# A change to a kernel

A Trainium2 kernel in raw Bass. Each change is traced through the code before it is run; then its result is given, and at the end why.

## The inputs

From the reference program:

~~~python
D_MODEL = 2048
BATCH = 1
SEQ = 256
DEPTH = 1
DEC_BATCH = 8
DEC_SEQ = 1
PAST_LEN = 2048
PAGE_SIZE = 128
POOL_WIDTH = D_MODEL // 2
POOL_WINDOWS = (2, 4, 8, 16)
N_POOL_GROUPS = len(POOL_WINDOWS)
POOL_GROUP = POOL_WIDTH // N_POOL_GROUPS
POOL_HIST = max(POOL_WINDOWS) - 1
CONV_WIDTH = D_MODEL // 2
CONV_K = 3
CONV_HIST = CONV_K - 1
D_FF = 4 * D_MODEL
IN_WIDTH = POOL_WIDTH + 3 * CONV_WIDTH + 2 * D_MODEL
N_ADA = 6
ALPHA = (2 * DEPTH) ** 0.25
BETA = (8 * DEPTH) ** -0.25
LN_EPS = 1e-5
kernel_name = "gated_pool_shortconv_deepnorm_adaln_step"
_drawn_inputs = setup_inputs
def setup_inputs(seed: int = 0) -> dict:
    key = jax.random.key(seed)
    ks = jax.random.split(key, 32)
    f32 = jnp.float32
    def nrm(k, shape, s):
        return jax.random.normal(k, shape, f32) * s
    d = {}
    d["x_prompt"] = nrm(ks[0], (BATCH, SEQ, D_MODEL), 1.0)
    d["x_sample"] = nrm(ks[1], (DEC_BATCH, DEC_SEQ, D_MODEL), 1.0)
    d["state_pool"] = nrm(ks[2], (DEPTH, DEC_BATCH, POOL_HIST, POOL_WIDTH), 1.0)
    d["state_conv"] = nrm(ks[3], (DEPTH, DEC_BATCH, CONV_HIST, CONV_WIDTH), 1.0)
    d["c_prompt"] = nrm(ks[4], (BATCH, D_MODEL), 1.0)
    d["c_sample"] = nrm(ks[5], (DEC_BATCH, D_MODEL), 1.0)
    d["w_ada"] = nrm(ks[6], (DEPTH, D_MODEL, N_ADA * D_MODEL), 0.3 * D_MODEL ** -0.5)
    d["b_ada"] = nrm(ks[7], (DEPTH, N_ADA * D_MODEL), 0.02)
    d["w_in"] = nrm(ks[8], (DEPTH, D_MODEL, IN_WIDTH), D_MODEL ** -0.5)
    d["pool_grp_w"] = nrm(ks[9], (DEPTH, N_POOL_GROUPS, POOL_GROUP, POOL_GROUP), POOL_GROUP ** -0.5)
    d["pool_scale"] = 1.0 + nrm(ks[10], (DEPTH, POOL_WIDTH), 0.1)
    d["conv_w"] = nrm(ks[11], (DEPTH, CONV_K, CONV_WIDTH), CONV_K ** -0.5)
    d["w_pool_up"] = nrm(ks[12], (DEPTH, POOL_WIDTH, D_MODEL), POOL_WIDTH ** -0.5)
    d["w_conv_up"] = nrm(ks[13], (DEPTH, CONV_WIDTH, D_MODEL), CONV_WIDTH ** -0.5)
    d["w_o"] = nrm(ks[14], (DEPTH, D_MODEL, D_MODEL), BETA * D_MODEL ** -0.5)
    d["ln1_g"] = 1.0 + nrm(ks[15], (DEPTH, D_MODEL), 0.05)
    d["ln1_b"] = nrm(ks[16], (DEPTH, D_MODEL), 0.02)
    d["w_ff1"] = nrm(ks[17], (DEPTH, D_MODEL, D_FF), D_MODEL ** -0.5)
    d["b_ff1"] = nrm(ks[18], (DEPTH, D_FF), 0.02)
    d["w_ff2"] = nrm(ks[19], (DEPTH, D_FF, D_MODEL), BETA * D_FF ** -0.5)
    d["b_ff2"] = nrm(ks[20], (DEPTH, D_MODEL), 0.02)
    d["ln2_g"] = 1.0 + nrm(ks[21], (DEPTH, D_MODEL), 0.05)
    d["ln2_b"] = nrm(ks[22], (DEPTH, D_MODEL), 0.02)
    return d
def setup_inputs(seed=0):
    import zlib
    import numpy as np
    out = dict(_drawn_inputs(seed))
    spreads = {}
    factors = {'pool_scale': 7.652, 'ln1_b': 2.88, 'b_ff1': 8.0, 'b_ff2': 8.0, 'ln2_b': 2.831}
    for name, (base, spread) in spreads.items():
        noise = np.random.default_rng([zlib.crc32(name.encode()), seed]).standard_normal(out[name].shape)
        drawn = base * np.exp(spread * noise) if base else spread * noise
        out[name] = __import__('jax').numpy.asarray(drawn.astype(out[name].dtype))
    for name, factor in factors.items():
        out[name] = (out[name] * factor).astype(out[name].dtype)
    return out
~~~

## The kernel

This version passes the check below. Parts that the changes do not touch are left out, as marked.

~~~python
from contextlib import ExitStack
import concourse.bass as bass
from concourse import mybir
F32 = mybir.dt.float32
F32R = mybir.dt.float32r
ALU = mybir.AluOpType
ACT = mybir.ActivationFunctionType
ds = bass.ds
P = 128
D = 2048
PROMPT = 256
NS = 8
TOK = PROMPT + NS
SEQS = 1 + NS
NT = D // P
# ... lines 16 to 23 left out
KC = 4
UC = 512
MT = UC // P
# ... lines 27 to 29 left out
BANKS = 4
AR = 2
ADA_UNITS = D // P // KC
GW = 512
PAIRS = 4
HU = 7
HW = 2 * UC
# ... lines 37 to 59 left out
X_FIRST = 2
V_PS, S_PS = 192, 336
SH1, SC1, GA1, SH2, SC2, GA2 = (NT * i for i in range(6))
SECTIONS = (GA1, SH2, SC2, GA2)
BLOCK = 32
C_AT = SEQS
GAP_ADA = 12
GAP_HELD = 5
GAP_FIRST, GAP_NEXT = 2, (5, 3, 2)
U2_ALL = KC + 3
LN_D = 3 + MT
C_ID, C_SEL = 0, 128
C_FIX = C_SEL + GROUP * SEQS
C_HIST = C_FIX + 64
C_ALL = C_HIST + 4 * NS
POOL_HI, POOL_LO, WIN, CONV_HI, MIX_LO = 0, 8, 16, 16, 24
Z, XC, BC, CC = 0, 8, 16, 24
MIX_HI, H_LO = 16, 16
V_AT = 32
def build_layer(nc, a, o):
    with ExitStack() as ctx:
        def sb(name, shape, dt=F32):
            return ctx.enter_context(nc.sbuf_tensor(name, shape, dt))
# ... lines 83 to 86 left out
        def sem(name):
            return ctx.enter_context(nc.semaphore(name))
# ... lines 89 to 96 left out
        Uf = sb("Uf", [P, 2 * NT, TOK])
        U = overlay("U", [P, 2 * NT, TOK], F32R, at_u)
# ... lines 99 to 102 left out
        PB = sb("PB", [P, 2 * NT, TOK])
        H = overlay("H", [P, 2 * NT, TOK], F32R, at_p)
# ... lines 105 to 108 left out
        ada = sb("ada", [P, 6 * NT, SEQS])
        at_c = here()
        c_t = sb("c_t", [P, NT, C_AT + 32])
        at_row = here()
        ada_row = sb("ada_row", [P, UC])
        cst = sb("cst", [P, C_ALL])
# ... lines 115 to 119 left out
        ident = cst[:, C_ID:C_ID + P]
# ... lines 121 to 131 left out
        first_ada = [[eight_tiles(PB, 8 * u) for u in range(ADA_UNITS)],
# ... lines 133 to 153 left out
        banks = ctx.enter_context(nc.psum_tensor("main", [P, BANKS, 512], F32))
        bank = [banks[:, i, :] for i in range(BANKS)]
        ps_ada = ctx.enter_context(nc.psum_tensor("ps_ada", [P, 512], F32))
        ps_adat = ctx.enter_context(nc.psum_tensor("ps_adat", [P, 512], F32))
        ps_a = ctx.enter_context(nc.psum_tensor("ps_a", [P, 512], F32))
        ps_b = ctx.enter_context(nc.psum_tensor("ps_b", [P, 512], F32))
        raw_landed = [sem(f"raw_landed{i}") for i in range(RAW)]
        ada_landed = [sem(f"ada_landed{i}") for i in range(AR)]
        quad_landed = [sem(f"quad_landed{i}") for i in range(AR)]
        first_landed = [sem(f"first_landed{i}") for i in range(2 * ADA_UNITS)]
        gap_landed = [sem(f"gap_landed{i}") for i in range(GAP_ADA)]
        c_landed, x_landed, rest_landed, vec_landed, hist_landed = (
            sem("c_landed"), sem("x_landed"), sem("rest_landed"), sem("vec_landed"), sem("hist_landed"))
        hi_ready = sem("hi_ready")
# ... lines 168 to 176 stand in the diff
        psum_free = sem("psum_free")
        ada_used = sem("ada_used")
        row_copied = sem("row_copied")
        adat_ready = sem("adat_ready")
        ada_ready = sem("ada_ready")
        section_ready = sem("section_ready")
        c_t_psum, c_t_ready = sem("c_t_psum"), sem("c_t_ready")
        vec_psum, vec_ready = sem("vec_psum"), sem("vec_ready")
        hist_psum, hist_copied, hist_ready = sem("hist_psum"), sem("hist_copied"), sem("hist_ready")
        more_vec_landed, more_x_landed = sem("more_vec_landed"), sem("more_x_landed")
        x_psum, x_ready = sem("x_psum"), sem("x_ready")
        zeroed = sem("zeroed")
        u_ready = sem("u_ready")
# ... lines 190 to 222 left out
        w_half = a["w_in"][0].rearrange("(h c p) n -> h p c n", c=2, p=P)
# ... lines 224 to 231 left out
        ps_scale = bank[2]
# ... lines 233 to 264 left out
        def _(sp):
            def load_main(s, n, src, size=US):
                sp.wait_ge(unit_split, slot_free(n))
                chunks = size // src.shape[-1]
                dst = raw[:, s, 0:size].rearrange("p (c n) -> p c n", c=chunks)
                sp.dma_start(dst, src).then_inc(raw_landed[s], 16)
            def load_ada(b, u, col):
                s = u % AR
                sp.wait_ge(ada_used, slot_free(ADA_UNITS * (b - 2) + u))
                sp.dma_start(ada_u[:, s], w_ada[u][:, :, ds(col, UC)]).then_inc(ada_landed[s], 16)
# ... lines 275 to 277 left out
            def load_quad(q, i, units):
                b, n0, spare = q * 4 + i, q * 16, 40 - q * 16
                for u in units:
                    if u < AR:
                        sp.wait_ge(ada_used, slot_free(ADA_UNITS * (b - 2) + u))
                        dst, landing = ada_raw[:, u, :], ada_landed[u]
                    else:
                        sp.wait_ge(part_done, done(n0 - 1))
                        sp.wait_ge(ada_used, slot_free(ADA_UNITS * (b - 2) + u - AR))
                        dst = quad_slot(spare, u - AR)
                        landing = quad_landed[u - AR]
                    if i < 2:
                        col = ((SH1, SC1)[i] + q * 4 + 4) * P
                        sp.dma_start(by_chunk(dst), w_ada[u][:, :, col:col + UC]).then_inc(landing, 16)
                    else:
                        k = (q - 1) * 8 + (i - 2) * 4 + u
                        sp.dma_start(dst, section_rows(k, GA1)).then_inc(landing, 16)
# ... lines 295 to 297 left out
            def load_section_pair(b, j, k0, section):
                for u in range(j + 1 - AR, j + 1):
                    s = u % AR
                    sp.wait_ge(ada_used, slot_free(ADA_UNITS * (b - 2) + u))
                    sp.dma_start(ada_raw[:, s, :], section_rows(k0 + u, section)).then_inc(ada_landed[s], 16)
            def load_first(b, u):
                for h, tile in enumerate((SH1, SC1)):
                    col = (tile + 2 * b) * P
                    sp.dma_start(first_ada[b][u][:, :, h * 2 * P:(h + 1) * 2 * P],
                                 w_ada[u][:, :, col:col + 2 * P]).then_inc(first_landed[ADA_UNITS * b + u], 16)
            def load_in(n):
                if n < 2 * HU:
                    load_main(n % RAW, n, w_half[n // HU][:, :, half_cols(n)])
                else:
                    load_main(n % RAW, n, w_in[0][:, :, n * UC:(n + 1) * UC])
            sp.dma_start(raw[0:SEQS - NS, 3, :], a["c_prompt"]).then_inc(c_landed, 16)
            sp.dma_start(raw[SEQS - NS:SEQS, 3, :], a["c_sample"]).then_inc(c_landed, 16)
            xp = a["x_prompt"][0].rearrange("(t p) n -> t p n", p=P)
            first = raw[:, 0, :].rearrange("p (c n) -> p c n", c=2)
            for h, tile, landing in ((1, SC1, scale_landed), (0, SH1, first_landed)):
# ... lines 318 to 324 stand in the diff
            load_in(1)
            load_in(2)
            sp.wait_ge(c_t_psum, 1)
            for u in range(ADA_UNITS - 1):
                load_first(1, u)
                load_in(3 + u)
            load_first(1, ADA_UNITS - 1)
            load_pair(2, 1, (SH1 + 4) * P)
            load_in(6)
            load_in(7)
            for t in range(2):
                sp.dma_start(x_rows[:, t, UC:D], xp[t][:, UC:D]).then_inc(rest_landed, 16)
# ... lines 337 to 376 left out
            def load_gap(k):
                if k in gap_after:
                    sp.wait_ge(ada_used, gap_used(gap_after[k]))
                elif k < 2:
                    sp.wait_ge(ada_used, gap_used(-1))
                elif k < GAP_HELD:
                    sp.wait_ge(part_done, done(U_WO - 1))
                else:
                    sp.wait_ge(part_done, done(U_FF - 1))
                sp.dma_start(gap_slot[k], section_rows(ADA_UNITS + k, GA2)).then_inc(gap_landed[k], 16)
# ... lines 387 to 424 left out
            for k, (t, c) in enumerate(y_part):
                cols = slice(c * UC, (c + 1) * UC)
# ... lines 427 to 432 left out
        def _(pool):
# ... lines 434 to 463 left out
            for g, s in enumerate(sums):
                two = slice(2 * g, 2 * g + 2)
# ... lines 466 to 469 left out
            for g, s in enumerate(sums):
                two = slice(2 * g, 2 * g + 2)
# ... lines 472 to 516 left out
            pool.wait_ge(ada_used, section_used(3))
# ... lines 518 to 524 left out
            pool.wait_ge(part_done, done(U_FF + 3 * 32 + 15))
# ... lines 526 to 528 left out
            for c in range(4):
                cols = slice(c * UC, (c + 1) * UC)
# ... lines 531 to 550 left out
        def _(act):
            def hi_part(s, nth, n, size=US):
                act.wait_ge(raw_landed[s], landed(nth))
                act.wait_ge(part_done, split_slot_free(n))
                nc.scalar.activation(w_hi[:, s % HL, 0:size], raw[:, s, 0:size], ACT.Copy).then_inc(hi_ready, 1)
            act.dma_start(cst[:, :], a["cst"]).then_inc(c_landed, 16)
            act.dma_start(x_sample, a["x_sample"][:, 0, :]).then_inc(x_landed, 16)
            xp = a["x_prompt"][0].rearrange("(t p) n -> t p n", p=P)
            for t in range(2):
                act.dma_start(x_rows[:, t, 0:X_FIRST * P], xp[t][:, 0:X_FIRST * P]).then_inc(x_landed, 16)
# ... lines 561 to 574 stand in the diff
            def copy_x(tiles):
                for t in tiles:
                    act.wait_ge(x_psum, t + 1)
                    src = bank[t][:, 0:PROMPT] if t < X_FIRST else x_bank[t % 2][:, 0:PROMPT]
                    if t in (X_FIRST, X_FIRST + 1):
                        src = ps_a[:, (t - X_FIRST) * PROMPT:(t - X_FIRST + 1) * PROMPT]
                    r = nc.scalar.copy(X[:, t, 0:PROMPT], src)
                    if t == 0:
                        r = copy_samples(slice(0, X_FIRST), bank[0][:, PROMPT:PROMPT + X_FIRST * NS])
                    if t == X_FIRST:
                        r = copy_samples(slice(X_FIRST, NT), ps_b[:, S_PS:S_PS + (NT - X_FIRST) * NS])
                    r.then_inc(x_ready, 1)
            def second_u():
                act.wait_ge(ada_ready, 2)
                for t in (2, 3):
                    nc.scalar.activation(Uf[:, KC + t, 0:PROMPT], X[:, t, 0:PROMPT], ACT.Identity,
                                         bias=ada[:, SH1 + t, 0:1], scale=ada[:, SC1 + t, 0:1])
# ... lines 592 to 628 stand in the diff
                hi_part((n + 1) % RAW, (n + 1) // RAW, n + 1)
                if n == 1:
                    copy_x(range(X_FIRST, KC))
                if n == 3:
                    act.wait_ge(hist_psum, 1)
                    nc.scalar.copy(vec[:, 0:P], ps_b[:, V_PS:V_PS + P])
                    nc.scalar.copy(vec[:, V_B2:V_ALL], ps_b[:, V_PS + P:V_PS + P + NT])
                    for g, w in enumerate(POOL_W):
                        nc.scalar.mul(hist_sum[:, 2 * g:2 * g + 2, :],
                                      ps_b[:, 2 * g * NS:2 * (g + 1) * NS].rearrange("p (t s) -> p t s", t=2), 1.0 / w)
# ... lines 639 to 646 stand in the diff
                    copy_x((2 * n - 12, 2 * n - 11))
                if n == 12:
                    copy_row(2, 3)
            with act.Fori(1, 3) as q:
                for i in range(4):
                    b = act.snap(q * 4 + i)
                    n0 = act.snap(q * 16 + i * 4)
                    for j in range(4):
                        if j == 3 and i == 1:
                            copy_row(q + 2, b)
                        hi_part((j + 1) % RAW, b + (j + 1) // 4, n0 + (j + 1))
            act.wait_ge(u_ready, 5)
# ... lines 659 to 681 left out
            def pooled_hi(h):
                act.wait_ge(yp_out, h + 1)
                t = 4 * h
                nc.scalar.copy(U[:, POOL_HI + t:POOL_HI + t + 4, :],
                               Uf[:, POOL_LO + t:POOL_LO + t + 4, :]).then_inc(yp_hi, 1)
# ... lines 687 to 689 left out
            def stage_state():
                act.wait_ge(state_psum, 1)
                nc.scalar.copy(zs[0:ALL_ROWS, 0:512], ps_a[0:ALL_ROWS, :]).then_inc(state_staged, 1)
                nc.scalar.copy(zs[0:ALL_ROWS, 512:1024], ps_b[0:ALL_ROWS, :]).then_inc(state_staged, 1)
# ... lines 694 to 721 left out
            def scale_y(t):
                nc.scalar.activation(X[:, t, 0:PROMPT], G[:, t, 0:PROMPT], ACT.Identity,
                                     scale=vec[:, V_G2 + t:V_G2 + t + 1]).then_inc(y_tiles, 1)
# ... lines 725 to 730 left out
            def std(l):
                if l:
# ... lines 733 to 735 left out
                    nc.scalar.activation(stat_t[g_part], off[g_part, 0:PROMPT], ACT.Identity,
                                         scale=stat_l[g_part]).then_inc(off_parts, 1)
# ... lines 738 to 746 left out
            def scale_u2(t):
                nc.scalar.activation(Uf[:, t + t // 4 * 4 + 4, 0:PROMPT], G[:, t, 0:PROMPT], ACT.Identity,
                                     bias=ada[:, SH2 + t, 0:1], scale=ada[:, SC2 + t, 0:1])
# ... lines 750 to 763 left out
            for c in range(2, 4):
# ... lines 765 to 769 left out
                nc.scalar.copy(U[:, 8 * c:8 * c + 4, :], Uf[:, 8 * c + 4:8 * c + 8, :]).then_inc(u2_hi_ready, 1)
            def square(b, i):
# ... lines 772 to 775 left out
                nc.scalar.copy(H[:, 4 * i:4 * i + 4, :], r).then_inc(h_hi_ready, 1)
# ... lines 777 to 801 left out
            nc.scalar.activation(stat_t[b_part], rstd[b_part, 0:PROMPT], ACT.Identity,
                                 scale=stat_l[b_part]).then_inc(std_part, 1)
            act.wait_ge(col_ready, 1)
            for k in by_act:
                t, c = y_part[k]
                act.wait_ge(y_psum, k + 1)
                nc.scalar.activation(raw[:, t, c * UC:(c + 1) * UC], y_bank[k], ACT.Identity,
                                     scale=rcol[:, t:t + 1]).then_inc(y_by_act, 1)
                if k == 4:
                    act.wait_ge(ys_psum, 1)
                    nc.scalar.copy(raw[:, 2, 0:P], bank[0][:, 0:P]).then_inc(ys_copied, 1)
            t, c = y_part[by_act[-1]]
            act.wait_ge(y_by_act, len(by_act))
            act.dma_start(o["y_prompt"][0].rearrange("(t p) n -> t p n", p=P)[t][:, c * UC:(c + 1) * UC],
                          raw[:, t, c * UC:(c + 1) * UC]).then_inc(y_out, 16)
# ... lines 817 to 819 left out
        def _(dve):
            tt, ts, stt, cp = (nc.vector.tensor_tensor, nc.vector.tensor_scalar,
                               nc.vector.scalar_tensor_tensor, nc.vector.tensor_copy)
            def lo_part(s, n, size=US):
                dve.wait_ge(hi_ready, n + 1)
# ... lines 825 to 831 stand in the diff
                if len(tiles) == 2:
                    for k, tile in enumerate(tiles):
                        at = w - SEQS * (k + 1)
                        nc.vector.tensor_reduce(ada[:, ds(tile, MT), :], four[:, :, at:at + SEQS, :],
                                                mybir.AxisListType.X, ALU.add)
                    dve.drain()
                for k, tile in enumerate(tiles):
                    at = w - SEQS * (k + 1)
                    bias = vec[:, ds(tile + V_BADA, MT)].unsqueeze(2).to_broadcast([P, MT, SEQS])
                    part = ada[:, ds(tile, MT), :] if len(tiles) == 2 else src[:, :, at:at + SEQS]
                    r = tt(ada[:, ds(tile, MT), :], part, bias, ALU.add)
                r.then_inc(ada_ready, 1)
            def take_section(i):
                dve.wait_ge(ada_used, section_used(i))
# ... lines 846 to 848 left out
                bias = vec[:, tile + V_BADA:tile + V_BADA + NT].unsqueeze(2).to_broadcast([P, NT, SEQS])
                turned = ada_row[:, :].rearrange("p (t s) -> p t s", s=BLOCK)[:, :, 0:SEQS]
                tt(ada[:, tile:tile + NT, :], turned, bias, ALU.add).then_inc(section_ready, 1)
# ... lines 852 to 869 left out
            def split_u(q):
                hi4, lo4 = ds(q * 8, KC), ds(q * 8 + KC, KC)
                split(U[:, hi4, :], U[:, lo4, :], Uf[:, lo4, :]).then_inc(u_ready, 1)
# ... lines 873 to 876 left out
            cp(c_t[:, :, C_AT:C_AT + SEQS], ps_adat[:, 0:NT * SEQS].rearrange("p (t s) -> p t s", t=NT)).then_inc(c_t_ready, 1)
# ... lines 878 to 892 left out
            dve.wait_ge(vec_psum, 1)
            cp(vec[:, P:2 * P], ps_a[:, 0:P]).then_inc(vec_ready, 1)
# ... lines 895 to 899 left out
            def lo_piece(n, p):
                if n == 0 and p < 2:
                    dve.wait_ge(half_hi, p + 1)
                else:
                    dve.wait_ge(hi_ready, n + 1)
                if n < 2 * HU:
                    cols = slice(p * 2 * P, (p + 1) * 2 * P)
                    lo, r, hi = (w.rearrange("p (c n) -> p c n", c=2)[:, :, cols]
                                 for w in (w_lo[:, n % HL, :], raw[:, n % RAW, :], w_hi[:, n % HL, :]))
                else:
                    cols = slice(p * P, (p + 1) * P)
                    lo, r, hi = (w.rearrange("p (c n) -> p c n", c=KC)[:, :, cols]
                                 for w in (w_lo[:, n % HL, :], raw[:, n % RAW, :], w_hi[:, n % HL, :]))
# ... lines 913 to 922 stand in the diff
            def shift_samples(t):
# ... lines 924 to 954 stand in the diff
                   ALU.subtract).then_inc(u_ready, 1)
            dve.wait_ge(x_ready, X_FIRST)
            take_first_scale()
            take_first_shift()
            lo_piece(0, 0)
            lo_first_u(0).then_inc(u_tile, 1)
            lo_first_u(1).then_inc(u_ready, 1)
# ... lines 962 to 969 stand in the diff
                    src = banks[:, p % 2 * 2:p % 2 * 2 + 2, 0:TOK]
                    dve.wait_ge(part_done, done(n, p))
                    if n < HU:
                        cp(dst, src).then_inc(psum_free, 1)
                    else:
                        tt(dst, src, dst, ALU.add).then_inc(psum_free, 1)
                    if p == 0:
# ... lines 977 to 982 stand in the diff
                v, y = PB[:, CC:CC + PT, :], PB[:, XC:XC + PT, :]
                if at == 3:
                    dve.wait_ge(hist_ready, 1)
                    dve.drain().then_inc(z_ready, 1)
                if at == 8:
# ... lines 988 to 990 left out
                if at == 9:
# ... lines 992 to 1011 left out
                if at == 14:
                    dve.drain()
                    tt(H[:, XC:XC + PT, :], y, U[:, CONV_HI:CONV_HI + PT, :].bitcast(F32),
                       ALU.subtract).then_inc(yc_ready, 1)
            def in_block(q, i, steady=True):
                for j in range(4):
                    last = not steady and i == 3 and j == 3
                    lo_part((j + 1) % RAW, q * 16 + 4 * i + j + 1, GW if last else US)
                    for m in range(MT):
                        t = 16 * i + 4 * j + m
                        dst = PB[:, t, :] if t < 32 else G[:, t - 32, :]
                        dve.wait_ge(part_done, done(q * 16 + 4 * i + j, m))
                        tt(dst, bank[m][:, 0:TOK], dst, ALU.add).then_inc(psum_free, 1)
# ... lines 1025 to 1037 left out
            def first_tiles(n, tiles):
                for m in tiles:
                    dve.wait_ge(part_done, done(n, m))
                    cp(G[:, 4 * n + m - 32, :], bank[m][:, 0:TOK]).then_inc(psum_free, 1)
# ... lines 1042 to 1073 left out
            def up_piece(p):
                dve.wait_ge(hi_ready, U_UP + 1)
                lo, r, hi = (w.rearrange("p (c n) -> p c n", c=KC)[:, :, p * P:(p + 1) * P]
# ... lines 1077 to 1093 left out
            def up_block(n, first=False):
# ... lines 1095 to 1107 left out
                lo = Mf[:, ds(n * 4, MT), :]
# ... lines 1109 to 1225 left out
            def lo_u2(c, t, n):
                dve.wait_ge(u2_hi_ready, c)
                hi = t + t // KC * KC
# ... lines 1229 to 1264 left out
            def ff_quarter(q, first=False, last=False):
                for i in range(4):
                    for j in range(4):
                        if j == 2:
                            for m in range(MT):
                                t = 4 * i + m
                                dve.wait_ge(part_done, done(q * 32 + U_FF + 4 * i + 3, m))
                                bias = vec[:, ds(q * 16 + V_BFF1 + t, 1)]
# ... lines 1273 to 1317 left out
            nc.vector.reciprocal(rcol[:, :], ps_ada[:, 0:2]).then_inc(col_ready, 1)
            dve.drain()
            for k in by_dve:
                t, c = y_part[k]
                dve.wait_ge(y_psum, k + 1)
                ts(raw[:, t, c * UC:(c + 1) * UC], y_bank[k], rcol[:, t:t + 1], None, ALU.mult).then_inc(y_by_dve, 1)
        @block.tensor
        def _(pe):
            mm = nc.tensor.matmul
            def three(out, w, x_hi, x_lo, start, stop):
                wh, wl = w
                mm(out, wh, x_hi, start=start, stop=False)
                mm(out, wh, x_lo, start=False, stop=False)
                return mm(out, wl, x_hi, start=False, stop=stop)
            def w_of(s, c, m, width=UC):
                cols = slice(c * width + m * P, c * width + (m + 1) * P)
                return w_hi[:, s, cols], w_lo[:, s, cols]
            def tile_of(tensor, t):
                return tensor[:, ds(t, 1), :].rearrange("p a n -> p (a n)")
            def unit(j, n, t0, hi, lo, first=True, last=True, early=None, pieces=None):
                if not pieces:
                    pe.wait_ge(unit_split, split_done(n))
                for m in range(MT):
# ... lines 1341 to 1349 left out
                    r.then_inc(part_done, 1)
            def four_chunks(u, w, at=C_AT, first=True, last=True):
                for j in range(KC):
                    r = mm(ps_ada[32 * j:32 * j + 32, :], c_t[:, KC * u + j, ds(at, 32)], w[:, j, :],
                           start=first and u == 0, stop=last and u == ADA_UNITS - 1)
                return r
            def hist_sums(tiles):
                for t in tiles:
                    g = C_HIST + NS * (t // 2)
                    mm(ps_b[:, NS * t:NS * (t + 1)], hist[0:NS * HIST, t * P:(t + 1) * P],
                       cst[0:NS * HIST, g:g + NS], start=True, stop=True)
            def hist_turn(tiles):
                for t in tiles:
                    c0 = PT * NS + NS * CH * t
                    r = nc.tensor.transpose(ps_b[:, c0:c0 + NS * CH], hist[0:NS * CH, (PT + t) * P:(PT + t + 1) * P],
                                            ident[0:NS * CH, 0:NS * CH])
                r.then_inc(hist_psum, 1)
            def first_half_unit(u, h):
                if h:
# ... lines 1369 to 1415 stand in the diff
                    if n == 2:
                        hist_sums((2 * p, 2 * p + 1))
            def section_unit(i, k, w):
                blocks = w.rearrange("p (t j s) -> p j t s", j=KC, s=BLOCK)
                for j in range(KC):
                    r = mm(section_bank[i][BLOCK * j:BLOCK * j + BLOCK, :], c_t[:, k, C_AT:C_AT + BLOCK], blocks[:, j],
                           start=k == 0, stop=k == NT - 1)
                r.then_inc(ada_used, 1)
            def landed_pairs(b):
                early = isinstance(b, int) and b < A_QUAD
                return (b - 2) * 2 - (0 if early else A_LAST - A_QUAD)
            def ada_quad(q, i, units):
                b = q * 4 + i
                for u in units:
# ... lines 1430 to 1432 left out
                    else:
                        pe.wait_ge(quad_landed[u - AR], (b - A_QUAD + 1) * 16)
                        w = quad_slot(40 - q * 16, u - AR)
                    if i < 2:
                        if u == 0 and i == 0:
                            pe.wait_ge(row_copied, q + 2)
                        four_chunks(u, by_chunk(w), SEQS * i, i == 0, i == 1).then_inc(ada_used, 1)
# ... lines 1440 to 1444 left out
            def section_pair(b, j, i, k0):
                if j % AR == 0:
                    for u in range(j, j + AR):
                        pe.wait_ge(ada_landed[u % AR], (landed_pairs(b) + u // AR + 1) * 16)
                        section_unit(i, k0 + u, ada_raw[:, u % AR, :])
            def ada_unit(b, u, g, at, first, last):
                pe.wait_ge(ada_landed[u % AR], (landed_pairs(b) + u // AR + 1) * 16)
                if u == 0 and first:
                    pe.wait_ge(row_copied, g)
                four_chunks(u, ada_u[:, u % AR], at, first, last).then_inc(ada_used, 1)
            def ada_pair(b, j, g, at, first, last):
# ... lines 1456 to 1472 stand in the diff
            for t in range(NT):
                r = nc.tensor.transpose(ps_adat[:, SEQS * t:SEQS * (t + 1)], raw[0:SEQS, 3, t * P:(t + 1) * P],
                                        ident[0:SEQS, 0:SEQS])
            r.then_inc(c_t_psum, 1)
            pe.wait_ge(c_t_ready, 1)
            def turn_x(tiles):
                for t in tiles:
                    if t >= KC + 2:
                        pe.wait_ge(x_ready, t - 1)
                    b = bank[t] if t < X_FIRST else x_bank[t % 2]
                    if t in (X_FIRST, X_FIRST + 1):
                        b = ps_a[:, (t - X_FIRST) * PROMPT:(t - X_FIRST + 1) * PROMPT]
                    for k in range(2):
                        r = nc.tensor.transpose(b[:, k * P:(k + 1) * P], x_rows[:, k, t * P:(t + 1) * P], ident)
                    r.then_inc(x_psum, 1)
            def warm(count):
                for k in range(count):
                    nc.tensor.transpose(bank[3][:, 0:P], ident, ident)
            def turn_samples(tiles, dst):
                for t in tiles:
                    c0 = NS * (t - tiles[0])
                    nc.tensor.transpose(dst[:, c0:c0 + NS], x_sample[:, t * P:(t + 1) * P], ident[0:NS, 0:NS])
            first_half_unit(0, 1)
            first_half_unit(1, 1)
            pe.wait_ge(x_landed, 3 * 16)
            turn_samples(range(X_FIRST), bank[0][:, PROMPT:TOK + NS])
            turn_x(range(X_FIRST))
            pe.wait_ge(vec_landed, len(VECTORS) * 16)
            nc.tensor.transpose(ps_a[:, 0:P], ada_row[:, 0:P], ident).then_inc(vec_psum, 1)
# ... lines 1502 to 1521 stand in the diff
                if n == 3:
                    pe.wait_ge(more_vec_landed, len(MORE_VECTORS) * 16)
                    nc.tensor.transpose(ps_b[:, V_PS:V_PS + P], more_vec[:, 0, 0:P], ident)
                    nc.tensor.transpose(ps_b[:, V_PS + P:V_PS + P + NT], more_vec[0:NT, 1, 0:P], ident[0:NT, 0:NT])
                    hist_turn(range(PT))
                    second_unit(0)
                    second_unit(1)
# ... lines 1529 to 1541 stand in the diff
                    pe.wait_ge(x_ready, KC)
                    pe.wait_ge(hist_copied, 1)
                if HU <= n < HU + 6:
                    turn_x((2 * n - 10, 2 * n - 9))
            n = 2 * HU
            for m in range(MT):
                pe.wait_ge(lo_pieces, PAIRS * n + m + 1)
                if m % 2 == 0:
                    pe.wait_ge(psum_free, pair_free(PAIRS * n + m // 2))
                for c in range(KC):
                    r = three(bank[m][:, 0:TOK], w_of(n % HL, c, m), U[:, c, :], U[:, KC + c, :], c == 0, c == KC - 1)
                r.then_inc(part_done, 1)
            unit(n + 1, n + 1, 4 * (n + 1), (U, 0), (U, KC))
            def in_unit(q, i, j):
                unit(j, q * 16 + i * 4 + j, q * 64 + i * 16 + 4 * j, (U, q * 8), (U, q * 8 + KC))
            def quads(q, i, j):
                units = range(ADA_UNITS) if j == 3 else ()
                if q == 1 and i == 0:
                    units = {0: range(AR), 3: range(AR, ADA_UNITS)}.get(j, ())
                ada_quad(q, i, units)
            for q in (1, 2):
                for i in range(4):
                    for j in range(4):
                        quads(q, i, j)
# ... lines 1566 to 1572 stand in the diff
                for j in range(4):
                    section_pair(i + A_LAST, j, 1, i * 4)
                    in_unit(3, i, j)
            pe.wait_ge(pooled_ready, 1)
            for g in range(4):
                pe.wait_ge(unit_split, split_done(U_GRP + g))
                for m in range(2):
# ... lines 1580 to 1585 left out
                    r.then_inc(part_done, MT // 2)
            pe.wait_ge(cols_gathered, 1)
            pe.wait_ge(section_ready, 1)
            for t in range(PT):
                b, cols = (ps_a, ps_b)[t // 4], slice(t % 4 * P, t % 4 * P + P)
                r = nc.tensor.transpose(b[0:ALL_ROWS, cols], last_cols[:, t, :], ident)
            r.then_inc(state_psum, 1)
            def up_block(n, with_ada=True):
                for j in range(4):
# ... lines 1595 to 1597 left out
                    hi, lo = (((U, POOL_HI + k), (U, POOL_LO + k)), ((U, CONV_HI + k), (H, XC + k)))[j // 2]
# ... lines 1599 to 1604 left out
            pe.wait_ge(ada_ready, 5)
# ... lines 1606 to 1608 left out
            def pe_early_mean(l):
                pe.wait_ge(ln_in, 2 * l + 1)
                mm(ps_a[:, 0:TOK], ones, early_sum, start=True, stop=True).then_inc(ln_mean, 1)
# ... lines 1612 to 1650 left out
            at = gap_ada(0, GAP_FIRST)
# ... lines 1652 to 1674 left out
            at = gap_ada(at, GAP_NEXT[0])
# ... lines 1676 to 1757 left out
~~~

## The check

Each version is built for the chip and then run in the instruction-level simulator with its race detector on. The run must end, and the outputs must be finite and agree with the reference within bounds. A version can fail by a data race, a semaphore race, a deadlock, NaN or inf, wrong values, a read of memory that it has not written, or a refusal by the build. The simulator fills memory that was never written with NaN and refuses most reads of bytes that still belong to an earlier tile. The race detector takes semaphore waits and drains, with what follows from them, as order. Queue order serves between TensorE's matmuls and transposes, except in the row-tile case below; on another engine it does not order a compute instruction's write after an earlier compute instruction's read, whatever the distance. It also counts as data races, when nothing orders them, two engines on one PSUM bank and 32-partition quadrant, reads included; two matmuls from different row tiles of one tiling mode into one bank and quadrant; and two Pool instructions in which different Q7 cores both read or both write the same 16 partitions, the cores being counted from each operand's start partition. A wait on an engine's compute instruction covers its earlier compute instructions. Most reads of SBUF or PSUM bytes last written under another tensor's name are refused, padding included.

## Change 1, to the kernel above

~~~diff
--- before.py
+++ after.py
@@ -168,9 +168,7 @@
         half_landed, half_hi, lo_pieces = sem("half_landed"), sem("half_hi"), sem("lo_pieces")
         u_samples, u_hi_ready = sem("u_samples"), sem("u_hi_ready")
         scale_landed = [sem(f"scale_landed{i}") for i in range(ADA_UNITS)]
-        scale_rows, scale_copied, scale_turned = sem("scale_rows"), sem("scale_copied"), sem("scale_turned")
-        scale_ready, u_scaled, u_shifted, u_tile = (
-            sem("scale_ready"), sem("u_scaled"), sem("u_shifted"), sem("u_tile"))
+        scale_rows, scale_ready, u_tile = sem("scale_rows"), sem("scale_ready"), sem("u_tile")
         unit_split = sem("unit_split")
         first_rows = sem("first_rows")
         part_done = sem("part_done")
@@ -318,7 +316,9 @@
                 for u in range(ADA_UNITS):
                     sp.dma_start(first_ada[0][u][:, :, h * 2 * P:(h + 1) * 2 * P],
                                  w_ada[u][:, :, tile * P:(tile + 2) * P]).then_inc(landing[u], 16)
-            sp.dma_start(first[:, :, 0:UC], w_half[0][:, :, 0:UC]).then_inc(half_landed, 16)
+            for p in range(2):
+                cols = slice(p * 2 * P, (p + 1) * 2 * P)
+                sp.dma_start(first[:, :, cols], w_half[0][:, :, cols]).then_inc(half_landed, 16)
             for t in range(2):
                 sp.dma_start(x_rows[:, t, X_FIRST * P:UC], xp[t][:, X_FIRST * P:UC]).then_inc(more_x_landed, 16)
             sp.dma_start(first[:, :, UC:HW], w_half[0][:, :, UC:HW]).then_inc(raw_landed[0], 16)
@@ -561,14 +561,11 @@
             for at, n, name in VECTORS:
                 act.dma_start(ada_row[at % P:at % P + n, 0:P], vector_rows(name)).then_inc(vec_landed, 16)
             def copy_row(g, b):
-                if isinstance(b, int) and b < 2:
-                    act.wait_ge(first_rows, b + 1)
+                act.wait_ge(ada_used, (b - 1) * ADA_UNITS + AR)
+                if isinstance(g, int):
+                    act.wait_ge(ada_ready, g)
                 else:
-                    act.wait_ge(ada_used, (b - 1) * ADA_UNITS + AR)
-                if isinstance(b, int) and b == 0:
-                    act.wait_ge(vec_psum, 1)
-                else:
-                    act.wait_ge(adat_ready, g)
+                    act.wait_ge(adat_ready, g - 2)
                 nc.scalar.copy(ada_row[:, :], ps_ada[:, :]).then_inc(row_copied, 1)
             def copy_samples(tiles, src):
                 return nc.scalar.copy(X[:, tiles, PROMPT:TOK], src.rearrange("p (t s) -> p t s", s=NS))
@@ -592,37 +589,30 @@
                 act.drain()
                 act.wait_ge(u_samples, 2)
                 nc.scalar.copy(U[:, 2:4, :], Uf[:, KC + 2:KC + 4, :]).then_inc(u_hi_ready, 1)
-            def copy_scale_row():
-                act.wait_ge(scale_rows, 1)
-                act.wait_ge(vec_psum, 1)
-                nc.scalar.copy(ada_row[:, 2 * P:UC], ps_scale[:, 2 * P:UC]).then_inc(scale_copied, 1)
             def scale_first_u():
                 act.wait_ge(scale_ready, 1)
                 for t in range(2):
                     nc.scalar.activation(Uf[:, KC + t, 0:PROMPT], X[:, t, 0:PROMPT], ACT.Identity,
-                                         scale=ada[:, SC1 + t, 0:1]).then_inc(u_scaled, 1)
-            def copy_shift_row():
-                act.wait_ge(first_rows, 1)
-                nc.scalar.copy(ada_row[:, 0:2 * P], ps_ada[:, 0:2 * P]).then_inc(row_copied, 1)
+                                         scale=ada[:, SC1 + t, 0:1])
+                act.drain()
             def first_hi(p):
+                act.wait_ge(half_landed, 16 * (p + 1))
                 hi, r = (w[:, 0, :].rearrange("p (c n) -> p c n", c=2)[:, :, p * 2 * P:(p + 1) * 2 * P]
                          for w in (w_hi, raw))
                 nc.scalar.activation(hi, r, ACT.Copy).then_inc(half_hi, 1)
             def first_u(t):
-                act.wait_ge(u_shifted, t + 1)
-                nc.scalar.copy(U[:, t, :], Uf[:, KC + t, :]).then_inc(u_hi_ready, 1)
+                act.wait_ge(ada_ready, 1)
+                nc.scalar.activation(U[:, t, 0:PROMPT], Uf[:, KC + t, 0:PROMPT], ACT.Identity,
+                                     bias=ada[:, SH1 + t, 0:1]).then_inc(u_hi_ready, 1)
             def half_of(w, h):
                 return w[:, 0, :].rearrange("p (c n) -> p c n", c=2)[:, :, h * UC:(h + 1) * UC]
             copy_x(range(X_FIRST))
-            copy_scale_row()
             scale_first_u()
-            copy_shift_row()
-            act.wait_ge(half_landed, 16)
             act.wait_ge(part_done, split_slot_free(0))
             first_hi(0)
             first_u(0)
+            first_u(1)
             first_hi(1)
-            first_u(1)
             act.wait_ge(raw_landed[0], landed(0))
             nc.scalar.activation(half_of(w_hi, 1), half_of(raw, 1), ACT.Copy).then_inc(hi_ready, 1)
             for n in range(N_IN):
@@ -639,8 +629,6 @@
                     nc.scalar.copy(hist_conv[:, :, :].rearrange("p t (k s) -> p t k s", k=CH),
                                    ps_b[:, PT * NS:PT * NS * 3].rearrange("p (t s k) -> p t k s", t=PT, k=CH)
                                    ).then_inc(hist_copied, 1)
-                if n == 5:
-                    copy_row(1, 1)
                 if n == 6:
                     second_u()
                 if 8 <= n < 14:
@@ -825,7 +813,7 @@
                 tt(w_lo[:, s % HL, 0:size], raw[:, s, 0:size], w_hi[:, s % HL, 0:size].bitcast(F32),
                    ALU.subtract).then_inc(unit_split, 1)
             def take_ada(g, *tiles):
-                dve.wait_ge(adat_ready, g + 1)
+                dve.wait_ge(adat_ready, g - 1)
                 w = len(tiles) * SEQS
                 src = ps_adat[:, 0:MT * w].rearrange("p (t s) -> p t s", t=MT)
                 four = ps_adat[:, :].rearrange("p (t g s) -> p t s g", t=MT, g=KC)
@@ -913,10 +901,13 @@
                 tt(lo, r, hi.bitcast(F32), ALU.subtract).then_inc(lo_pieces, 1)
                 if p == PAIRS - 1:
                     dve.drain().then_inc(unit_split, 1)
-            two = ps_adat[:, 0:MT * SEQS].rearrange("p (t s) -> p t s", t=MT)
-            def take_two(tile, k):
+            def turn_first(bank, at, blocks):
+                cols = slice(at * BLOCK, (at + blocks) * BLOCK)
+                return nc.vector.transpose(ada_row[:, cols], bank[:, 0:blocks * BLOCK])
+            def take_two(tile, at):
                 bias = vec[:, V_BADA + tile:V_BADA + tile + 2].unsqueeze(2).to_broadcast([P, 2, SEQS])
-                return tt(ada[:, tile:tile + 2, :], two[:, 2 * k:2 * k + 2, :], bias, ALU.add)
+                turned = ada_row[:, at * BLOCK:(at + 2) * BLOCK].rearrange("p (t s) -> p t s", s=BLOCK)
+                return tt(ada[:, tile:tile + 2, :], turned[:, :, 0:SEQS], bias, ALU.add)
             def scale_samples(t):
                 return tt(Uf[:, KC + t:KC + t + 2, PROMPT:TOK], X[:, t:t + 2, PROMPT:TOK],
                           ada[:, SC1 + t:SC1 + t + 2, 1:SEQS], ALU.mult)
@@ -924,31 +915,39 @@
                 s2 = Uf[:, KC + t:KC + t + 2, PROMPT:TOK]
                 return tt(s2, s2, ada[:, SH1 + t:SH1 + t + 2, 1:SEQS], ALU.add)
             def take_second():
-                dve.wait_ge(adat_ready, 2)
-                take_two(SH1 + 2, 0)
-                take_two(SC1 + 2, 1).then_inc(ada_ready, 1)
+                dve.wait_ge(first_rows, 2)
+                turn_first(ps_ada, 8, 4).then_inc(row_copied, 1)
+                dve.drain()
+                take_two(SH1 + 2, 8)
+                take_two(SC1 + 2, 10).then_inc(ada_ready, 1)
                 dve.drain()
                 dve.wait_ge(x_ready, 2 * X_FIRST)
                 scale_samples(2)
                 dve.drain()
                 shift_samples(2).then_inc(u_samples, 1)
             def take_first_scale():
-                dve.wait_ge(scale_turned, 1)
-                take_two(SC1, 1).then_inc(scale_ready, 1)
+                dve.wait_ge(scale_rows, 1)
+                turn_first(ps_scale, 4, 2)
+                dve.drain()
+                take_two(SC1, 4).then_inc(scale_ready, 1)
                 dve.drain()
                 scale_samples(0)
             def take_first_shift():
-                dve.wait_ge(adat_ready, 1)
-                take_two(SH1, 0).then_inc(ada_ready, 1)
-                dve.drain()
-                shift_samples(0).then_inc(u_samples, 1)
-                for t in range(2):
-                    dve.wait_ge(u_scaled, t + 1)
-                    u = Uf[:, KC + t, 0:PROMPT]
-                    ts(u, u, ada[:, SH1 + t, 0:1], None, ALU.add).then_inc(u_shifted, 1)
+                dve.wait_ge(first_rows, 1)
+                turn_first(ps_ada, 6, 2).then_inc(row_copied, 1)
+                dve.drain()
+                take_two(SH1, 6).then_inc(ada_ready, 1)
+                dve.drain()
+                shift_samples(0)
+                dve.drain()
+                hi, lo = U[:, 0:2, PROMPT:TOK], slice(KC, KC + 2)
+                cp(hi, Uf[:, lo, PROMPT:TOK]).then_inc(u_samples, 1)
+                dve.drain()
+                tt(U[:, lo, PROMPT:TOK], Uf[:, lo, PROMPT:TOK], hi.bitcast(F32), ALU.subtract)
             def lo_first_u(t):
                 dve.wait_ge(u_hi_ready, t + 1)
-                return tt(U[:, KC + t, :], Uf[:, KC + t, :], U[:, t, :].bitcast(F32), ALU.subtract)
+                return stt(U[:, KC + t, 0:PROMPT], Uf[:, KC + t, 0:PROMPT], ada[:, SH1 + t, 0:1],
+                           U[:, t, 0:PROMPT].bitcast(F32), ALU.add, ALU.subtract)
             def lo_second_u():
                 dve.wait_ge(u_hi_ready, 3)
                 tt(U[:, KC + 2:KC + 4, :], Uf[:, KC + 2:KC + 4, :], U[:, 2:4, :].bitcast(F32),
@@ -962,8 +961,6 @@
             lo_piece(0, 1)
             lo_piece(0, 2)
             def half_block(n):
-                if n == HU - 1:
-                    take_second()
                 for p in range(PAIRS):
                     t = n % HU * 8 + 2 * p
                     dst = PB[:, t:t + 2, :] if t < 32 else G[:, t - 32:t - 30, :]
@@ -977,6 +974,8 @@
                         lo_piece(n, PAIRS - 1)
                     else:
                         lo_piece(n + 1, p - 1)
+                    if n == HU - 2 and p == 1:
+                        take_second()
                     if n == HU - 1 and p == 1:
                         lo_second_u()
             def conv_step(at):
@@ -1369,47 +1368,57 @@
                     pe.wait_ge(scale_landed[u], 16)
                 else:
                     pe.wait_ge(first_landed[u], 16)
-                cols = slice(h * 2 * P, (h + 1) * 2 * P)
+                out = ps_scale if h else ps_ada
                 for j in range(KC):
-                    out = ps_scale if h else ps_ada
-                    r = mm(out[32 * j:32 * j + 32, cols], c_t[:, KC * u + j, C_AT:C_AT + 32],
-                           first_ada[0][u][:, j, cols], start=u == 0, stop=u == ADA_UNITS - 1)
+                    blocks = first_ada[0][u][:, j, h * 2 * P:(h + 1) * 2 * P].rearrange("p (t q s) -> p q t s",
+                                                                                       q=KC, s=BLOCK)
+                    for q in range(KC):
+                        r = mm(out[BLOCK * q:BLOCK * q + BLOCK, 0:2 * BLOCK], c_t[:, KC * u + j, C_AT:C_AT + BLOCK],
+                               blocks[:, q], start=u == 0 and j == 0, stop=u == ADA_UNITS - 1 and j == KC - 1)
                 if u == ADA_UNITS - 1:
                     r.then_inc(scale_rows if h else first_rows, 1)
-            def first_turn(h):
-                if h:
-                    pe.wait_ge(scale_copied, 1)
-                else:
-                    pe.wait_ge(row_copied, 1)
-                for m in (2 * h, 2 * h + 1):
-                    r = mm(ps_adat[:, SEQS * m:SEQS * (m + 1)], ada_row[:, m * P:(m + 1) * P],
-                           cst[:, C_SEL:C_SEL + SEQS], start=True, stop=True)
-                r.then_inc(scale_turned if h else adat_ready, 1)
             def second_unit(u):
                 if u == 0:
                     pe.wait_ge(row_copied, 1)
                 pe.wait_ge(first_landed[ADA_UNITS + u], 2 * 16)
-                r = four_chunks(u, first_ada[1][u])
+                for j in range(KC):
+                    blocks = first_ada[1][u][:, j].rearrange("p (t q s) -> p q t s", q=KC, s=BLOCK)
+                    for q in range(KC):
+                        r = mm(ps_ada[BLOCK * q:BLOCK * q + BLOCK, 0:4 * BLOCK], c_t[:, KC * u + j, C_AT:C_AT + BLOCK],
+                               blocks[:, q], start=u == 0 and j == 0, stop=u == ADA_UNITS - 1 and j == KC - 1)
                 if u == ADA_UNITS - 1:
                     r.then_inc(first_rows, 1)
                 elif u < AR:
                     r.then_inc(ada_used, 1)
+            def first_pair():
+                w = [w_of(0, c, e, HW) for e in range(2) for c in range(2)]
+                acc = [bank[e][:, 0:TOK] for e in range(2)]
+                pe.wait_ge(u_samples, 1)
+                pe.wait_ge(u_hi_ready, 1)
+                pe.wait_ge(half_hi, 1)
+                for e in range(2):
+                    mm(acc[e], w[2 * e][0], U[:, 0, :], start=True, stop=False)
+                pe.wait_ge(lo_pieces, 1)
+                for e in range(2):
+                    mm(acc[e], w[2 * e][1], U[:, 0, :], start=False, stop=False)
+                pe.wait_ge(u_tile, 1)
+                for e in range(2):
+                    mm(acc[e], w[2 * e][0], U[:, KC, :], start=False, stop=False)
+                pe.wait_ge(u_ready, 1)
+                for e in range(2):
+                    r = three(acc[e], w[2 * e + 1], U[:, 1, :], U[:, KC + 1, :], False, True)
+                r.then_inc(part_done, 1)
             def half_unit(n):
                 h = n // HU
                 if n == 0:
-                    pe.wait_ge(u_tile, 1)
+                    first_pair()
                 else:
                     pe.wait_ge(u_ready, h + 1)
-                for p in range(PAIRS):
+                for p in range(1 if n == 0 else 0, PAIRS):
                     pe.wait_ge(lo_pieces, PAIRS * n + p + 1)
                     if PAIRS * n + p >= 2:
                         pe.wait_ge(psum_free, pair_free(PAIRS * n + p))
-                    order = [(e, c) for e in range(2) for c in range(2)]
-                    if n == 0 and p == 0:
-                        order = [(e, c) for c in range(2) for e in range(2)]
-                    for k, (e, c) in enumerate(order):
-                        if n == 0 and p == 0 and k == 2:
-                            pe.wait_ge(u_ready, 1)
+                    for e, c in ((e, c) for e in range(2) for c in range(2)):
                         r = three(bank[p % 2 * 2 + e][:, 0:TOK], w_of(n % HL, c, 2 * p + e, HW), U[:, 2 * h + c, :],
                                   U[:, KC + 2 * h + c, :], c == 0, c == 1)
                     r.then_inc(part_done, 1)
@@ -1456,17 +1465,12 @@
                 if j % AR == 0:
                     for u in range(j, j + AR):
                         ada_unit(b, u, g, at, first, last)
-            def ada_turn(g, blocks=1):
+            def ada_turn(g):
                 pe.wait_ge(row_copied, g + 1)
-                if not (isinstance(g, int) and g == 0):
-                    pe.wait_ge(ada_ready, g)
-                w = blocks * SEQS
+                pe.wait_ge(ada_ready, g)
                 for m in range(MT):
                     row = ada_row[:, m * P:(m + 1) * P]
-                    if blocks == 2:
-                        r = nc.tensor.transpose(ps_adat[:, m * P:(m + 1) * P], row, ident)
-                    else:
-                        r = mm(ps_adat[:, w * m:w * (m + 1)], row, cst[:, C_SEL:C_SEL + w], start=True, stop=True)
+                    r = nc.tensor.transpose(ps_adat[:, m * P:(m + 1) * P], row, ident)
                 r.then_inc(adat_ready, 1)
             pe.sem_inc(part_done, HL * MT)
             pe.wait_ge(c_landed, 3 * 16)
@@ -1502,20 +1506,18 @@
             first_half_unit(2, 1)
             first_half_unit(3, 1)
             first_half_unit(0, 0)
-            first_turn(1)
+            turn_samples(range(X_FIRST, NT), ps_b[:, S_PS:512])
             first_half_unit(1, 0)
             warm(6)
             first_half_unit(2, 0)
             warm(6)
             first_half_unit(3, 0)
-            warm(5)
-            first_turn(0)
-            pe.wait_ge(more_x_landed, 2 * 16)
-            pe.wait_ge(vec_ready, 1)
-            turn_samples(range(X_FIRST, NT), ps_b[:, S_PS:512])
-            turn_x(range(X_FIRST, KC))
-            warm(2)
+            warm(8)
             for n in range(2 * HU):
+                if n == 1:
+                    pe.wait_ge(more_x_landed, 2 * 16)
+                    pe.wait_ge(vec_ready, 1)
+                    turn_x(range(X_FIRST, KC))
                 if n == 2:
                     pe.wait_ge(x_ready, KC)
                     pe.wait_ge(hist_landed, 2 * 16)
@@ -1529,13 +1531,11 @@
                 if n == 5:
                     second_unit(2)
                     second_unit(3)
-                if n == HU - 1:
-                    ada_turn(1)
                 if n >= HU - 1 and n % 2 == 0:
                     b, j = divmod(n - HU + 1, 4)
                     ada_pair(b + 2, j, 2, SEQS * b, b == 0, b == 1)
                 if n == 2 * HU - 1:
-                    ada_turn(2, 2)
+                    ada_turn(2)
                 half_unit(n)
                 if n == HU:
                     pe.wait_ge(rest_landed, 2 * 16)
@@ -1566,7 +1566,7 @@
                         pe.wait_ge(u_ready, q + 2)
                         in_unit(q, i, j)
                     if i == 1:
-                        ada_turn(q + 2, 2)
+                        ada_turn(q + 2)
             pe.wait_ge(u_ready, 5)
             pe.wait_ge(row_copied, 5)
             for i in range(4):
~~~

### Trace

1. The diff, hunk by hunk.
 - Semaphores: `scale_copied`, `scale_turned`, `u_scaled`, `u_shifted` are removed.
 - SP: the first half of unit 0 becomes two DMAs into `raw[:, 0]`, both on `half_landed`.
 - ACT `copy_row`: waits become `ada_used`, then `ada_ready` or `adat_ready` at g-2.
 - ACT start: row copies are gone; `first_hi(p)` waits `half_landed` at 16*(p+1); `first_u` writes `U` with the shift as bias.
 - ACT loop: `copy_row(1, 1)` is gone.
 - DVE: `take_ada` waits g-1; `turn_first` transposes `ps_scale` or `ps_ada` into `ada_row`; sample columns are split separately; `lo_first_u` is an stt; `take_second` moves to n = 5.
 - PE: first and second ada units use 32-column blocks; `first_turn` is gone; `first_pair` is new; `turn_samples` moves up and `turn_x(2..3)` moves to n = 1; `ada_turn` has one form.

2. The block layout comes first. `rearrange("p (t q s) -> p q t s", q=KC, s=BLOCK)` over 256 columns gives t = 2, so `blocks[:, q]` is [128, 2, 32] and the output is 32 partitions by 64 columns. Row 32q + seq, column 32t + s holds tile column t*128 + 32q + s. A 32×32 block transpose puts it at partition 32q + s, column 32t + seq, and `take_two` takes `turned[:, :, 0:SEQS]`. For `take_second`, t runs over 4: blocks 8, 9 are SH1+2, SH1+3 and blocks 10, 11 are SC1+2, SC1+3. The values land where they are wanted.

3. Does the start flag destroy a partial sum? Each q owns one quadrant, and `start=u == 0 and j == 0` fires once per q. The Trainium skill's PSUM page says the clear covers the bank on the quadrants written, so another q is untouched. The scale uses bank 2 and the shift uses `ps_ada`. The sums are whole.

4. Bank reuse. DVE reads bank 2 in `take_first_scale`. PE next writes bank 2 in unit 0 at p = 1, after `lo_pieces` reaches 2, which `lo_piece(0, 1)` raises later on DVE. `warm` writes bank 3 only. `ps_ada` is rewritten by `second_unit(0)` after `row_copied` 1, incremented by the shift's transpose, and by `ada_pair` for g = 2 after `row_copied` 2, incremented in `take_second`. Banks 0 and 1 are rewritten by `first_pair` after `u_hi_ready` 1, which ACT raises after `copy_x(range(X_FIRST))`. No overlap of two engines appears here.

5. `ada_row` columns. The vectors land in 0:128, scale goes to 128:192, shift to 192:256 and the second units to 256:384. The whole-row `copy_row(2, 3)` waits `ada_ready` 2, incremented by the last `take_two` of `take_second`, so the earlier reads are complete.

6. Renumbered counts. `row_copied` gets 1 and 2 from DVE, then 3, 4, 5 from `copy_row`. `ada_turn(2)` waits 3, and the later `pe.wait_ge(row_copied, 5)` is reached. `adat_ready` now starts with `ada_turn(2)` giving 1; `take_ada(2)` waits 1, and `copy_row` with g = 3 waits 1. These agree.

7. The early U. `scale_first_u` ends in `act.drain()`, and `first_u` waits `ada_ready` 1. DVE writes columns 256:264 of `U` and ACT writes 0:256. `lo_first_u` waits `u_hi_ready`, so its `Uf` and `U` inputs are complete, and its shift scalar was drained. In `first_pair`, `U[:, 0]` has `u_samples` and `u_hi_ready`; `U[:, KC]` has `u_tile`, behind the sample subtraction on DVE; `U[:, 1]` and `U[:, KC + 1]` have `u_ready`, whose producer waited for `u_hi_ready` 2. Weight indices 2e and 2e+1 are c = 0 and c = 1 for output e. The arithmetic holds.

8. Could the moves deadlock? At n = 1 PE waits `more_x_landed` and `vec_ready`, both from early work. ACT's `copy_x(2..3)` stands after `hi_part(2)`; even if that needs unit 0 finished, PE finishes unit 0 before n = 1. PE at n = 2 needs `x_ready` 4, which follows. `take_second` at n = 5 needs `first_rows` 2, and PE runs `second_unit(3)` before `half_unit(5)`. `second_u` at n = 6 needs `ada_ready` 2, already on its way. No cycle is visible.

9. The moved `turn_samples` needs `x_sample`, covered by `x_landed` at 3*16, all three of that semaphore's DMAs. It writes `ps_b` 336:448, which ACT reads after `x_psum` 3. `hist_sums` follows `x_ready` 4, so that reader has finished.

10. Now the split load. SP issues, for p = 0 and 1, `sp.dma_start(first[:, :, cols], w_half[0][:, :, cols]).then_inc(half_landed, 16)`, with no wait between. Both are in flight on one semaphore, whose final value is 32. ACT does `act.wait_ge(half_landed, 16 * (p + 1))`, so p = 0 waits for 16. Must those 16 be the first DMA's?

11. Each DMA spans 128 partitions and runs on up to 16 engines, each posting +1. The skill's DMA page says that completion is not FIFO per issuing engine, and that with two DMAs in flight on one semaphore the lower wait can pass on early increments of the later DMA. For example, 12 from the first and 4 from the second make 16 while four engines of the first still write `raw[:, 0]` columns 0:256 of each chunk. `first_hi(0)` reads exactly those columns.

12. Does anything else hold `first_hi(0)` back? Before it stand `copy_x`, on `x_psum`; `scale_first_u`, on `scale_ready`; and `part_done` at `split_slot_free(0)`, a count PE pre-increments with `pe.sem_inc(part_done, HL * MT)`. None follows from the completion of the first half DMA. PE reads the `scale_landed` and `first_landed` loads issued earlier on SP, but the completion of loads issued before the first half DMA shows nothing of its completion. The removed version had a single DMA and a single 16, which were unambiguous. The wait for 32 is sound; the wait for 16 is not.

13. Other shared landing semaphores printed here are awaited at their full total (`more_x_landed` 32, `c_landed` 48, `first_landed[ADA_UNITS + u]` 32) or have the next DMA held by a used count, as in `load_ada`. They do not share the fault.

14. Weighing: layout, banks, counts and early U close on printed lines. The partial wait on `half_landed` can be met by increments of two unordered DMAs, at the very start of the kernel, whatever the data turn out to be. The same gap leaves ACT's read of `raw` unordered against a DMA write, but the semaphore is the root and is met first. The forecast is a semaphore race on `half_landed`.

Verdict before the run: it fails with a semaphore race (chance of passing: 10 in 100).

### Result

The version failed with a semaphore race.

~~~text
SemaphoreRace: Activation (I-924) waits for semaphore $134 half_landed >= 16, which can be met by SP (I-71) (incremented it to 16) and also by SP (I-72) (incremented it to 32): on hardware the wait may pass after either.
~~~

## Trying a fix

Steps 10 to 12 found it: SP (I-71) and SP (I-72) are the two unordered first-half DMAs, and Activation (I-924) is behind the `first_hi(0)` wait for half_landed >= 16 on $134. Each DMA needs its own semaphore, which keeps the split load.

~~~diff
--- before.py
+++ after.py
@@ -166,5 +166,6 @@
             sem("c_landed"), sem("x_landed"), sem("rest_landed"), sem("vec_landed"), sem("hist_landed"))
         hi_ready = sem("hi_ready")
-        half_landed, half_hi, lo_pieces = sem("half_landed"), sem("half_hi"), sem("lo_pieces")
+        half_landed = [sem(f"half_landed{i}") for i in range(2)]
+        half_hi, lo_pieces = sem("half_hi"), sem("lo_pieces")
         u_samples, u_hi_ready = sem("u_samples"), sem("u_hi_ready")
         scale_landed = [sem(f"scale_landed{i}") for i in range(ADA_UNITS)]
@@ -319,5 +320,5 @@
             for p in range(2):
                 cols = slice(p * 2 * P, (p + 1) * 2 * P)
-                sp.dma_start(first[:, :, cols], w_half[0][:, :, cols]).then_inc(half_landed, 16)
+                sp.dma_start(first[:, :, cols], w_half[0][:, :, cols]).then_inc(half_landed[p], 16)
             for t in range(2):
                 sp.dma_start(x_rows[:, t, X_FIRST * P:UC], xp[t][:, X_FIRST * P:UC]).then_inc(more_x_landed, 16)
@@ -597,5 +598,5 @@
                 act.drain()
             def first_hi(p):
-                act.wait_ge(half_landed, 16 * (p + 1))
+                act.wait_ge(half_landed[p], 16)
                 hi, r = (w[:, 0, :].rearrange("p (c n) -> p c n", c=2)[:, :, p * 2 * P:(p + 1) * 2 * P]
                          for w in (w_hi, raw))
~~~

Each wait for 16 now has one possible producer, the DMA that writes the columns `first_hi(p)` reads, so both the semaphore race and the data race behind it close. The patch adds one semaphore where the change removed four. No other printed line uses `half_landed`; a use in a left-out line would break the build. The remaining risk is a second fault in the renumbered counts or the early U, which the trace found sound. Chance of passing: 87 in 100.

The patched version failed with a data race.

~~~text
PsumBankConflict: PSUM bank conflict (core 0): Activation READ(ps_a) and the earlier PE WRITE(ps_a) both use PSUM bank 6, partitions 0-31, and nothing orders them: the earlier instruction is PE instruction #237 and engine Activation is only synchronized with PE instructions through #235. Two engines may not access one 2048-byte PSUM bank within the same 32-partition quadrant at the same time, reads included and whether or not their bytes overlap (here partitions 0-127 on PE and 0-127 on Activation): the bank is one single-ported RAM per partition and the hardware does not arbitrate. On trn2 the NEFF runs to completion and NRT reports TRAINIUM_NC_ERROR_TYPE_PSUM_COLLISION (NRT_EXEC_COMPLETED_WITH_ERR, code 1004), a colliding read can return corrupted data and a colliding Activation or DVE write is mostly dropped; measured for every pairing of a PE write, an Activation read or write and a DVE read or write in one block, clean across quadrants and across banks. Order the two with a semaphore wait, or put them on different banks. (neuron-cc's scheduler fences such pairs, in a pass concou
~~~

### A second try, on top of the first

The first fault is gone; another that it hid now shows. The message, cut at its end, puts an Activation read of `ps_a` against PE #237, with Activation ordered only through #235. `turn_x(range(X_FIRST, KC))` writes tiles 2 and 3 into two halves of `ps_a`, two transposes each, so #237 is most likely tile 3's last and #235 tile 2's. `copy_x` reads tile 2 after `x_psum` 3, while tile 3 may still be written. Formerly `turn_x` preceded unit 0, and `hi_part(2)`, by its likely wait for unit 0's `part_done`, covered both tiles. The change moved `turn_x` to n = 1, behind unit 0. The repair must make the first reader of the shared bank wait for `x_psum` KC. Waiting in `copy_x` keeps the move.

~~~diff
--- before.py
+++ after.py
@@ -573,5 +573,5 @@
             def copy_x(tiles):
                 for t in tiles:
-                    act.wait_ge(x_psum, t + 1)
+                    act.wait_ge(x_psum, KC if t == X_FIRST else t + 1)
                     src = bank[t][:, 0:PROMPT] if t < X_FIRST else x_bank[t % 2][:, 0:PROMPT]
                     if t in (X_FIRST, X_FIRST + 1):
~~~

At tile 2 ACT now waits for `x_psum` 4, raised by tile 3's last transpose, so PE's writes to `ps_a` are complete before either copy. Neither tile's transposes wait on `x_ready`, and PE waits for `x_ready` KC only at n = 2, so no cycle arises. Tiles 0 and 1 lie in separate banks and keep their waits. A further bank conflict or race in the reordered start could still have been hidden, since the run stopped early. Chance of passing: 83 in 100.

The patched version passed the check.

The run confirms that both patches together pass the check; it was not run on a chip. The patch cures both faults. It gives up the overlap of ACT's tile 2 copy with PE's tile 3 transposes, which one bank cannot allow, and keeps the split load and moved `turn_x`. "Must" in the second cause is too strong: the message also offers "different banks". The wait on `part_done` in `hi_part` is printed, but the definition of `split_slot_free` is left out, so the account of what ordered the two engines before the change is inferred. The try's "only at `n = 2`" is not exact: PE waits for `x_ready` KC again at `n == HU`. That wait comes later, so it closes no cycle.

## Why change 1 failed

The rule comes from the Trainium skill's page on DMA: with two unordered DMAs in flight on one semaphore, a wait for 16 can pass before the first has landed, on early increments of the other. Before the change one DMA and one wait for 16 protected these lines, since the whole transfer alone could meet that wait.

The second fault's rule is in the message: two engines may not access one bank and 32-partition quadrant at the same time, whether or not their bytes overlap. A count raised per tile orders a read after that tile and the earlier ones, not after the next tile written to the same bank.

A chip could be harmed by the first fault too: that DMA page reports stale data observed on trn2 from two DMAs in flight on one semaphore, and here ACT could copy columns of `raw` that have not landed. This kernel was not run on a chip.

The trace in hindsight. The forecast was right, and for the right cause. Steps 10 and 11 decided it. Step 14 is false in one point: it says that the banks close on printed lines, and the pair in `ps_a` does not.

Step 12's claim that `split_slot_free(0)` is met by the pre-increment rests on a left-out definition; the result agrees with it but does not show the value.

The bank check in step 4 and the look at `copy_x` in step 8 left that pair untested: step 8 asked only whether the moved `turn_x` could deadlock, not whether `x_psum` 3 still kept ACT's copy of tile 2 apart from PE's transposes of tile 3. The first run stopped before it, and the first try's run reported it. In the patched version the wait for 4 closes it.

To carry over. When one DMA is split into several that are in flight together, check that each wait below the total has its own semaphore, because a partial count does not tell which transfer has landed. When a group of PSUM writes is moved, check each access by another engine to the same bank and 32-partition quadrant against every one of those writes, not only against the write whose data it reads.
